# A change to a kernel

A Trainium2 kernel in raw Bass. Each change is traced through the code before it is run; then its result is given, and at the end why.

## The inputs

From the reference program:

~~~python
D_MODEL = 2048
BATCH = 1
SEQ = 128
DEPTH = 2
DEC_BATCH = 1
DEC_SEQ = 128
PAST_LEN = 128
GRID_W = 64
N_MIXERS = 2
NA_HEADS = 16
NA_HEAD_DIM = D_MODEL // NA_HEADS
NA_WIN_ROWS = 8
NA_WIN_COLS = 16
GLA_HEADS = 4
GLA_KEY_DIM = D_MODEL // 2
GLA_VAL_DIM = D_MODEL
GLA_DK = GLA_KEY_DIM // GLA_HEADS
GLA_DV = GLA_VAL_DIM // GLA_HEADS
GLA_GATE_RANK = 16
GLA_GATE_NORM = 16.0
GLA_CHUNK = 64
D_FF = 4 * D_MODEL
ROPE_THETA = 10000.0
EPS = 1e-6
ATTN_Q_BLOCK = 128
N_NA_LAYERS = (DEPTH + 1) // 2
N_GLA_LAYERS = DEPTH // 2
NEG_INF = -1e30
kernel_name = 'hybrid_natten_gla_diffusion_step'
_drawn_inputs = setup_inputs
def setup_inputs(seed: int = 0) -> dict:
    key = jax.random.key(seed)
    ks = jax.random.split(key, 24)
    nrm = lambda k, shape, s: jax.random.normal(k, shape, jnp.float32) * s
    d = D_MODEL
    return {
        'x_prompt': nrm(ks[0], (BATCH, SEQ, d), 1.0),
        'x_sample': nrm(ks[1], (DEC_BATCH, DEC_SEQ, d), 1.0),
        'cache_na_k': nrm(ks[2], (DEC_BATCH, N_NA_LAYERS, NA_HEADS, PAST_LEN, NA_HEAD_DIM), 1.0),
        'cache_na_v': nrm(ks[3], (DEC_BATCH, N_NA_LAYERS, NA_HEADS, PAST_LEN, NA_HEAD_DIM), 1.0),
        'state_gla': nrm(ks[4], (DEC_BATCH, N_GLA_LAYERS, 2, GLA_HEADS, GLA_DK, GLA_DV), 1.0),
        'c': nrm(ks[5], (DEC_BATCH, d), 1.0),
        'c_ctx': nrm(ks[6], (d,), 1.0),
        'w_ada': nrm(ks[7], (DEPTH, d, 6 * d), 0.5 * d ** -0.5),
        'b_ada': nrm(ks[8], (DEPTH, 6 * d), 0.01),
        'norm_g': 1.0 + nrm(ks[9], (DEPTH, 4, d), 0.01),
        'w_qkv_na': nrm(ks[10], (N_NA_LAYERS, d, 3 * d), d ** -0.5),
        'w_o_na': nrm(ks[11], (N_NA_LAYERS, d, d), d ** -0.5),
        'rpb_na': nrm(ks[12], (N_NA_LAYERS, NA_HEADS, 2 * NA_WIN_ROWS - 1, 2 * NA_WIN_COLS - 1), 0.1),
        'w_qkvg_gla': nrm(ks[13], (N_GLA_LAYERS, d, 2 * GLA_KEY_DIM + 2 * GLA_VAL_DIM), d ** -0.5),
        'w_a1_gla': nrm(ks[14], (N_GLA_LAYERS, 2, d, GLA_GATE_RANK), d ** -0.5),
        'w_a2_gla': nrm(ks[15], (N_GLA_LAYERS, 2, GLA_GATE_RANK, GLA_KEY_DIM), GLA_GATE_RANK ** -0.5),
        'b_a_gla': nrm(ks[16], (N_GLA_LAYERS, 2, GLA_KEY_DIM), 0.1),
        'g_head_gla': 1.0 + nrm(ks[17], (N_GLA_LAYERS, GLA_DV), 0.01),
        'w_o_gla': nrm(ks[18], (N_GLA_LAYERS, GLA_VAL_DIM, d), GLA_VAL_DIM ** -0.5),
        'w1_mlp': nrm(ks[19], (DEPTH, d, D_FF), d ** -0.5),
        'w2_mlp': nrm(ks[20], (DEPTH, D_FF, d), D_FF ** -0.5),
    }
def setup_inputs(seed=0):
    import zlib
    import numpy as np
    out = dict(_drawn_inputs(seed))
    spreads = {}
    factors = {'state_gla': 15.741,
     'norm_g': 3.66,
     'rpb_na': 4.019,
     'g_head_gla': 64.0,
     'cache_na_k': 8.0,
     'cache_na_v': 8.0}
    for name, (base, spread) in spreads.items():
        noise = np.random.default_rng([zlib.crc32(name.encode()), seed]).standard_normal(out[name].shape)
        drawn = base * np.exp(spread * noise) if base else spread * noise
        out[name] = __import__('jax').numpy.asarray(drawn.astype(out[name].dtype))
    for name, factor in factors.items():
        out[name] = (out[name] * factor).astype(out[name].dtype)
    return out
~~~

## The kernel

This version passes the check below. Parts that the changes do not touch are left out, as marked.

~~~python
import concourse.bass as bass
from concourse import mybir
from contextlib import ExitStack
import numpy as np
P = 128
D = 2048
KC = D // P
TOK = 128
T2 = 2 * TOK
FF = 4 * D
HID_GROUPS = FF // D
ADA = 6 * D
UNIT_ROWS = 1024
UKC = UNIT_ROWS // P
UC = 256
UNIT = UKC * UC
NA_H = 16
# ... lines 18 to 20 left out
LINE = 2 * GRID_W - 1
N_DR = 3
GLA_H = 4
DK = 256
DV = 512
KEY = GLA_H * DK
CHUNK = 64
# ... lines 28 to 47 left out
    after = [s > t, s < t]
# ... lines 49 to 58 left out
def build_program(nc, x_prompt, x_sample, cache_na_k, cache_na_v, state_gla, c, c_ctx, w_ada, b_ada, norm_g,
# ... lines 60 to 67 left out
    AX = mybir.AxisListType
    ds = bass.ds
    ctx = ExitStack()
    with ctx:
# ... lines 72 to 74 left out
        def sem(name):
            if name not in sems:
                sems[name] = ctx.enter_context(nc.semaphore(name))
            return sems[name]
        with nc.sbuf_tensor("HID", [P, KC, 2 * T2], f32r) as HID:
            pass
        SCR = sb("SCR", [P, 3 * KC * T2])
        with nc.sbuf_tensor("HM", [P, KC, 2 * T2], f32r) as HM:
            pass
        TMP = sb("TMP", [P, 2 * KC * T2])
        X = sb("X", [P, 2, D])
# ... lines 86 to 90 left out
        BASE = sb("BASE", [P, P + 2])
        ONES = sb("ONES", [P, P])
        MODT = sb("MODT", [P, 2 * ADA_BLOCKS, 2])
# ... lines 94 to 97 left out
        GS = sb("GS", [P, 64])
        GAIN = sb("GAIN", [P, KC, 2])
        WINM = sb("WINM", [P, P])
        EPSC = sb("EPSC", [P, 1])
        ONEC = sb("ONEC", [P, 1])
        IDENT = BASE[:, 0:P]
        SEL = BASE[:, P:P + 2]
        S4 = KC * T2
        SQ = SCR[:, 0:S4].rearrange("p (c t) -> p c t", c=KC)
        Y = SCR[:, 2 * S4:3 * S4].rearrange("p (s n) -> p s n", s=2)
        YC = 512
# ... lines 109 to 116 stand in the diff
        RPT = CB[:, 0:P]
        FLIP = WINM[:, :]
        BIAS = CB[:, :].rearrange("p (h k) -> p h k", h=NA_H)
# ... lines 120 to 123 left out
        rpb_pad = nc.dram_tensor("rpb_pad", [N_DR, NA_H, LINE], f32, kind="Internal").ap()
        FC = 512
        FG = FC // P
        FIRST = [x.rearrange("p (c n) -> p c n", c=4) for x in (
            ADW[:, 0, :], ADW[:, 1, :], SCR[:, 2 * S4:2 * S4 + UNIT], SCR[:, 2 * S4 + UNIT:3 * S4])]
        FIRST_ROW = [CB[:, 0:FC], CB[:, FC:2 * FC]]
        FB = 6
        FN = FB * P
# ... lines 132 to 135 left out
        M_WO0 = M_QKV0 + 3 * D // UC
        M_MLP0 = M_WO0 + D // UC
        MLP_SLABS = 2 * HID_GROUPS * D // UC
        M_QKV1 = M_MLP0 + MLP_SLABS
        M_WO1 = M_QKV1 + 3 * D // UC
        M_MLP1 = M_WO1 + D // UC
        M_END = M_MLP1 + MLP_SLABS
        NB = D // UC // 2
# ... lines 144 to 157 left out
        bank_free = sem("bank_free")
# ... lines 159 to 166 left out
        sel_done = sem("sel_done")
        mod_done = sem("mod_done")
        square_done = sem("square_done")
# ... lines 170 to 176 stand in the diff
        xn_ready = sem("xn_ready")
        mod_x = sem("mod_x")
        mod_xs = sem("mod_xs")
# ... lines 180 to 183 left out
        SELB = psum[5]
        YB = [psum[0:2], psum[6:8]]
        GAIN_TB = psum[2]
# ... lines 187 to 192 stand in the diff
        gain_ready, gain_turned, gain_row = sem("gain_ready"), sem("gain_turned"), sem("gain_row")
        gain_stored, gain_in, y_gained = sem("gain_stored"), sem("gain_in"), sem("y_gained")
        diag_ready = sem("diag_ready")
        prompt_turned, sample_turned = sem("prompt_turned"), sem("sample_turned")
        prompt_xn, sample_xn = sem("prompt_xn"), sem("sample_xn")
        def out_units(g, n, a, per):
            if a is None:
# ... lines 200 to 205 stand in the diff
        SLABS = len(ORDER)
        LAST = SLABS - 1
        TAIL = NA_H - 2
        SLAB_OF = {kind: r for r, kind in enumerate(ORDER)}
# ... lines 210 to 212 left out
        OQ = SCR[:, 0:S4].rearrange("p (h t) -> p h t", h=NA_H)
        O_HI = HIDF[:, S4:2 * S4].rearrange("p (c t) -> p c t", c=KC)
        O_LO = HIDF[:, 0:S4].rearrange("p (c t) -> p c t", c=KC)
        RING = SCR[:, 2 * S4:3 * S4]
# ... lines 217 to 224 left out
        MAXES, NEGMAX, ROWSUM, RECIP = (
# ... lines 226 to 240 left out
        def attention_tensor(pe, unit, feature_body, token_body, ada_rows, ada_select):
            mm, turn = nc.tensor.matmul, nc.tensor.transpose
            def keys(h):
                j, p = h // 2, h % 2
                pe.wait_ge(bank_free, na_evacuated("K", j))
# ... lines 246 to 276 left out
            def outputs(h):
                j, p = h // 2, h % 2
                pe.wait_ge(probt_ready, NA_H if h >= TAIL else h + 1)
                pe.wait_ge(bank_free, na_evacuated("V", j))
# ... lines 281 to 327 left out
        def attention_scalar(act, split_hi, ada_row):
            actv = nc.scalar.activation
            def turned_keys(h):
# ... lines 331 to 334 left out
                actv(KCT[p], KEYS_B[h][:, 0:P], ACT.Copy).then_inc(kct_ready, 1)
                if p == 0 and j:
                    act.wait_ge(newk_out, 16 * j)
                actv(NEWK[:, DH * p:DH * p + DH], KEYS_B[h][:, P:2 * P], ACT.Copy).then_inc(newk_staged, 1)
            def exps(h):
                p = h % 2
                act.wait_ge(negmax_ready, h + 1)
                actv(PROB[h][:, 0:P], SCORE_B[h][:, 0:P], ACT.Exp, bias=NEGMAX[p][:, 0:1], scale=NA_SCALE,
                     accum_out=ROWSUM[p][:, 0:1])
                actv(PROB[h][:, P:3 * P], SCORE_B[h][:, P:3 * P], ACT.Exp, bias=NEGMAX[p][:, 1:2], scale=NA_SCALE,
                     accum_out=ROWSUM[p][:, 1:2]).then_inc(exp_done, 1)
            def turned_probs(h):
# ... lines 347 to 351 left out
                actv(PROBT[h], PROBT_B[h][:, 0:3 * P], ACT.Copy).then_inc(probt_ready, 1)
            def o_hi(q):
                act.wait_ge(o_copied, 4 * q + 4)
                actv(O_HI[:, 4 * q:4 * q + 4, :], OQ[:, 4 * q:4 * q + 4, :], ACT.Copy).then_inc(sem("o_hi"), 1)
# ... lines 356 to 375 left out
        def attention_vector(dve, split_lo, evacuate, ada_mod, halves):
            ts, tt = nc.vector.tensor_scalar, nc.vector.tensor_tensor
            def maxima(h):
# ... lines 379 to 381 left out
                nc.vector.reduce_max(MAXES[p][:, 1:2], SCORE_B[h][:, P:3 * P], AX.X).then_inc(sem("maxed"), 1)
                dve.wait_ge(sem("maxed"), h + 1)
                ts(NEGMAX[p], MAXES[p], -NA_SCALE, None, ALU.mult).then_inc(negmax_ready, 1)
            def normalise(h):
# ... lines 386 to 390 left out
                ts(PROB[h][:, P:3 * P], PROB[h][:, P:3 * P], RECIP[p][:, 1:2], None, ALU.mult).then_inc(probs_ready, 1)
            def copy_out(h):
                dve.wait_ge(o_done, h + 1)
                ts(OQ[:, h, :], OUT_B[h], 1.0, None, ALU.mult).then_inc(o_copied, 1)
            def o_lo(q):
                dve.wait_ge(sem("o_hi"), q + 1)
                h = slice(4 * q, 4 * q + 4)
                tt(O_LO[:, h, :], OQ[:, h, :], O_HI[:, h, :].bitcast(f32), ALU.subtract).then_inc(h_ready, 1)
# ... lines 399 to 485 left out
        R_QK, R_ITEM, R_G = D // UC, D // UC + 2, 2 * D // UC
# ... lines 487 to 507 left out
        def gla_tensor(pe, unit, body):
# ... lines 509 to 549 left out
            def inner(n):
# ... lines 551 to 553 left out
                for d in range(2):
                    for j in range(2):
                        at = DK * d + P * j
                        mm(ATT_B[:, P * d:P * d + P], KDEC[:, at:at + P], QDEC[:, at:at + P], start=(j == 0),
                           stop=(j == 1))
                for d in range(2):
                    keys = slice(CHUNK * d, CHUNK * d + CHUNK)
                    q = CHUNK * (1 - d)
                    for j in range(2):
                        at = DK * d + P * j + q
# ... lines 564 to 588 left out
            def turn_out(h):
# ... lines 590 to 594 left out
                for k in range(4 * h, 4 * h + 4):
                    bank = OUT_TB[2 * (h % 2) + (k % 4) // 2]
                    for s in range(2):
                        at = T2 * (k % 2) + TOK * s
# ... lines 599 to 640 left out
        def gla_scalar(act, split_hi):
            actv = nc.scalar.activation
# ... lines 643 to 667 left out
            def gate_silu(g):
                cols = slice(UC * g, UC * g + UC)
# ... lines 670 to 719 left out
        def gla_vector(dve, link, split_lo, evacuate):
            ts, tt, stt = nc.vector.tensor_scalar, nc.vector.tensor_tensor, nc.vector.scalar_tensor_tensor
# ... lines 722 to 725 left out
            def gate(n):
# ... lines 727 to 729 left out
                for d in range(2):
                    at = CHUNK - 1 + d
# ... lines 732 to 772 left out
            def fold(h):
                for t in range(2):
                    cols = slice(DV * h, DV * h + DV)
# ... lines 776 to 778 left out
            def multiply(g):
                cols = slice(UC * g, UC * g + UC)
# ... lines 781 to 792 left out
            def to(r):
# ... lines 794 to 797 left out
                cols = slice(UC * (r - R_G), UC * (r - R_G) + UC)
# ... lines 799 to 834 left out
        def gla_pool(pool):
            tt = nc.gpsimd.tensor_tensor
            linked = [0]
            def link(ins):
                linked[0] += 1
                ins.then_inc(sem("pool_own"), 1)
                pool.wait_ge(sem("pool_own"), linked[0])
# ... lines 842 to 862 left out
            def rotate(i):
                pool.wait_ge(bank_free, slab_evacuated(R_QK + 2 * i + 1))
                for x in range(2):
                    pairs = QKB[i % 2][:, x, 1, :].rearrange("p (h x n) -> p h x n", h=2, x=2)
                    x1, x2 = pairs[:, :, 0, :], pairs[:, :, 1, :]
# ... lines 868 to 891 left out
        def _(sp):
            def load_slab(m, w, row, col):
                for u in range(2):
                    sp.wait_ge(lo_done, m * 2 + u + 1)
                    src = w[ds(row + u * UNIT_ROWS, UNIT_ROWS), ds(col, UC)].rearrange("(c p) n -> p c n", p=P)
                    sp.dma_start(RAW[:, u, :].rearrange("p (c n) -> p c n", c=UKC), src).then_inc(raw_in[u], 16)
            def load_ada(a, layer, col):
                for u in range(2):
                    sp.wait_ge(ada0_used if u == 0 else ada_done, a + 1)
                    src = w_ada[layer, u * UNIT_ROWS:(u + 1) * UNIT_ROWS, ds(col, UC)] \
# ... lines 902 to 909 left out
            def load_out(m0, n, w, row, parts=range(4), ada=None):
                for x in parts:
                    sp.wait_ge(lo_done, m0 * 2 + (4 * n + x + 1))
                    src = w[ds(row + x * YC, YC), YC * n:YC * n + YC].rearrange("(c p) n -> p c n", p=P)
# ... lines 914 to 917 left out
            def load_first(t):
                j, shift = t // 2, t % 2
                col = (1 - shift) * D + FC * j
                for v in range(4):
                    if t:
                        sp.wait_ge(first_used, 4 * (t - 1) + v + 1)
                    src = w_ada[0, 4 * P * v:4 * P * (v + 1), col:col + FC].rearrange("(c p) n -> p c n", p=P)
                    sp.dma_start(FIRST[v], src).then_inc(first_in[v], 16)
            def load_first_weights(j):
                m = j + 1
                for u in range(2):
                    sp.wait_ge(lo_done, m * 2 + u + 1)
                    row = FC * j + 2 * P * u
                    src = wq0[row:row + 2 * P, 0:FN].rearrange("(c p) n -> p c n", p=P)
                    sp.dma_start(RAW[:, u, 0:FU].rearrange("p (c n) -> p c n", c=2), src).then_inc(raw_in[u], 16)
            sp.sem_inc(raw_in[0], 16)
            sp.sem_inc(raw_in[1], 16)
# ... lines 935 to 943 left out
            for s, x in enumerate((x_prompt, x_sample)):
                sp.dma_start(X[:, s, :], x[0]).then_inc(sem("x_in"), 16)
# ... lines 946 to 999 left out
            for q in range(8):
                s, cols = q % 2, slice(YC * (q // 2), YC * (q // 2) + YC)
                sp.wait_ge(x_ready, 8 * 3 + q + 1)
                sp.dma_start((y_prompt, y_sample)[s][0, :, cols], X[:, s, cols]).then_inc(sem("y_out"), 16)
            sp.wait_ge(sem("y_out"), 8 * 16)
        @block.tensor
        def _(pe):
            mm = nc.tensor.matmul
            pe.sem_inc(unit0_used, 3)
            pe.sem_inc(block_done, 6)
            pe.sem_inc(ada0_used, 1 + A_QKV0)
            pe.sem_inc(ada_done, 1 + A_QKV0)
            pe.sem_inc(sel_done, A_QKV0)
            def unit(m, s, u, body, quarter=None, between=None):
# ... lines 1014 to 1017 left out
                for b in range(2):
                    if u == 0:
                        pe.wait_ge(bank_free, m * 2 + b + 1)
# ... lines 1021 to 1032 left out
            def features_out(act):
                def body(bank, hi, lo, b, kc, k, first, last):
                    cols = slice(P * b, P * b + P)
# ... lines 1036 to 1082 left out
            def out_unit(m0, n, x, act):
                pe.wait_ge(lo_done, m0 * 2 + (4 * n + x + 3))
# ... lines 1085 to 1098 left out
            def turn_gain(m0, f):
                pe.wait_ge(gain_ready, f + 1)
                pe.wait_ge(bank_free, m0 * 2 + 4)
                mm(GAIN_TB[0:2 * KC, 0:P], GAIN[:, :, :].rearrange("p k b -> p (k b)"), IDENT, start=True,
                   stop=True).then_inc(gain_turned, 1)
            def out_slab(m0, n, act, waits, between, f=None):
                pe.wait_ge(bank_free, evacuated(m0, n - 2, 1) if n > 1 else m0 * 2 + 2)
                for x in range(4):
                    waits(x)
                    out_unit(m0, n, x, act)
                    between(n, x)
                    if f is not None and n == 0 and x == 1:
                        turn_gain(m0, f)
            def one_ada(a, extra=0):
                def between(n, x):
                    if a is None:
# ... lines 1115 to 1117 left out
                    elif n == 0 and extra:
                        unit_at = a + 1
                    else:
                        return
# ... lines 1122 to 1134 stand in the diff
                            k = 4 * g + j
                            end = mm(bank[:, P * j:P * j + P], X[:, b, P * k:P * k + P], DIAG[:, b, :], start=True,
                                     stop=True)
# ... lines 1138 to 1141 left out
            for a, n in enumerate(rows):
                end = nc.tensor.transpose(psum[7][:, off:off + n], SMALL[0:n, a, :], IDENT[0:n, 0:n])
# ... lines 1144 to 1160 left out
            def first_select(t):
# ... lines 1162 to 1164 left out
                at = 2 * FG * (t % 2)
# ... lines 1166 to 1169 left out
            def first_unit(j, u):
# ... lines 1171 to 1174 left out
                for c in range(2):
                    kc = FG * j + 2 * u + c
                    for b in range(FB):
                        cols = slice(P * b, P * b + P)
# ... lines 1179 to 1241 left out
        def _(act):
            actv = nc.scalar.activation
            def split_hi(m, s, n=UNIT, units=range(2)):
                for u in units:
# ... lines 1246 to 1250 left out
                    actv(WHI[:, 2 * s + u, 0:n], RAW[:, u, 0:n], ACT.Copy).then_inc(hi_done, 1)
            def ada_row(a):
                act.wait_ge(ada_done, a + 2)
                actv(MROW[:, :], ROWB[:, 0:UC], ACT.Copy).then_inc(row_ready, 1)
            def round_hidden(k, i, s):
                for b in range(2):
                    act.wait_ge(square_done, k + b + 1)
                    actv(HID[:, ds(i * 4 + (2 * s + b), 1), 0:T2].rearrange("p o t -> p (o t)"), RELU[:, b, :],
                         ACT.Copy).then_inc(hid_hi, 1)
            def step(m, s, ada=None, hidden=None, prefetch=True):
                if prefetch:
                    split_hi(m + 1, 1 - s)
                if ada is not None:
                    ada_row(ada)
                if hidden is not None:
                    round_hidden(*hidden)
            def stream(m, bodies, ada, a=0, start=0):
# ... lines 1268 to 1280 stand in the diff
                if f is not None and n:
                    out_squares(m0, f, n - 1)
                for a in ada[:1]:
                    ada_row(a)
                if not last:
# ... lines 1286 to 1306 stand in the diff
                    for k in range(4 * g, 4 * g + 4):
                        at = P * (k % 4)
                        end = actv(SQ[:, k, 0:TOK], bank[:, at:at + P], ACT.Identity, bias=MODT[:, shift + k, 0:1],
                                   scale=GAIN[:, k, 0:1])
                    end.then_inc(mod_x, 1)
                    modulated_hi(f, g)
            def modulate_group(f, shift, g):
                act.wait_ge(xn_ready, 4 * f + g + 1)
                for k in range(4 * g, 4 * g + 4):
                    end = actv(SQ[:, k, 0:TOK], SQ[:, k, 0:TOK], ACT.Identity,
                               bias=MODT[:, shift + k, 0:1], scale=GAIN[:, k, 0:1])
                end.then_inc(mod_x, 1)
                modulated_hi(f, g)
            def modulated_hi(f, g):
                act.wait_ge(mod_x, 4 * f + g + 1)
                act.wait_ge(mod_xs, 4 * f + g + 1)
                actv(HM[:, 4 * g:4 * g + 4, 0:T2], SQ[:, 4 * g:4 * g + 4, :], ACT.Copy).then_inc(hm_hi, 1)
            act.wait_ge(sem("ones_set"), 3)
            act.wait_ge(sem("small_turned"), 1)
            actv(NGT[:, :], psum[7][:, 0:P], ACT.Copy).then_inc(sem("gains_ready"), 1)
            actv(BT[:, :], psum[7][:, P:P + 2 * ADA_BLOCKS], ACT.Copy).then_inc(sem("biases_ready"), 1)
            actv(CC, psum[7][:, P + 2 * ADA_BLOCKS:P + 2 * ADA_BLOCKS + 2 * KC], ACT.Copy).then_inc(
                sem("cond_copied"), 1)
# ... lines 1330 to 1336 stand in the diff
                     ACT.Copy).then_inc(prompt_xn, 1)
            act.sem_inc(row_ready, A_QKV0)
            act.sem_inc(hi_done, 2)
            def first_row(t):
# ... lines 1341 to 1343 left out
                actv(FIRST_ROW[t % 2], FIRST_ROWB[:, :], ACT.Copy).then_inc(first_copied, 1)
# ... lines 1345 to 1348 left out
                modulate_group(0, 0, j)
            split_hi(M_REST, 1)
# ... lines 1351 to 1359 stand in the diff
                per = 2 * NB if last else GU
                if last:
# ... lines 1362 to 1366 left out
            def mlp_group(g, layer, m, a, per, complete=False, last=False):
                with act.Fori(0, NB) as i:
                    for s in range(2):
                        slab = g * (4 * NB) + i * 2 + (m + s)
                        ada = g * per + i + a if s == 0 and a is not None else None
                        step(slab, s, ada, (g * KC + i * 4 + (layer * HID_GROUPS * KC + 2 * s), i, s))
                m0 = g * (4 * NB) + (m + 2 * NB)
                f = 2 * layer + 1 if complete else None
# ... lines 1375 to 1395 stand in the diff
            ts = nc.vector.tensor_scalar
            own = sem("dve_own")
            count = [0]
            def link(ins):
                count[0] += 1
                ins.then_inc(own, 1)
                dve.wait_ge(own, count[0])
            dve.sem_inc(lo_done, 4)
            dve.sem_inc(bank_free, 10)
            dve.sem_inc(mod_done, 1 + A_QKV0)
            dve.sem_inc(hid_done, 2)
            def split_lo(m, s, n=UNIT, units=range(2)):
                for u in units:
                    dve.wait_ge(hi_done, m * 2 + u + 1)
                    tt(WLO[:, 2 * s + u, 0:n], RAW[:, u, 0:n], WHI[:, 2 * s + u, 0:n].bitcast(f32),
                       ALU.subtract).then_inc(lo_done, 1)
            def ada_mod(a, bank=SELB):
                dve.wait_ge(sel_done, a + 1)
                tt(MODT[:, ds(a * 2, 2), :], bank[:, 0:4].rearrange("p (b s) -> p b s", b=2),
                   BT[:, ds(a * 2, 2)].unsqueeze(2).broadcast_to([P, 2, 2]),
                   ALU.add).then_inc(mod_done, 1)
            def evacuate(m, s, how):
                for b in range(2):
                    dve.wait_ge(block_done, m * 2 + b + 5)
                    how(MAIN[2 * s + b], b).then_inc(bank_free, 1)
# ... lines 1421 to 1432 left out
            def halves(dst, bank):
                return nc.vector.reduce_sum(dst, bank.rearrange("p (h t) -> p t h", h=2), AX.X)
            def to_blocks(dst, first):
                return lambda i, s: lambda bank, b: halves(
                    dst[:, ds(i * 4 + (first + 2 * s + b), 1), :].rearrange("p o t -> p (o t)"), bank)
            def to_tokens(dst, col):
                return lambda i, s: lambda bank, b: ts(
                    dst[:, b, ds(i * (2 * UC) + (col + s * UC), UC)], bank[:, 0:UC], 1.0, None, ALU.mult)
# ... lines 1441 to 1462 stand in the diff
                    split_lo(m + 2, 0)
                for b in range(2):
                    bank, y = YB[n % 2][b][:, :], Y[:, b, YC * n:YC * n + YC]
                    dve.wait_ge(block_done, m * 2 + b + 7)
                    if add:
                        end = tt(y, bank, y, ALU.add)
# ... lines 1469 to 1480 stand in the diff
                link(ts(GAIN[:, :, :], MODT[:, first:first + KC, :], plus, None, ALU.add))
                link(tt(GAIN[:, :, :], GAIN[:, :, :],
                        ng.unsqueeze(2).broadcast_to([P, KC, 2]), ALU.mult))
# ... lines 1484 to 1513 stand in the diff
                        end = ts(SQ[:, k, TOK:T2], bank[:, at:at + P], GAIN[:, k, 1:2], MODT[:, shift + k, 1:2],
# ... lines 1515 to 1522 stand in the diff
                             ALU.mult, ALU.add)
                end.then_inc(mod_xs, 1)
            def modulated_lo(f, g):
                q = slice(4 * g, 4 * g + 4)
                dve.wait_ge(hm_hi, 4 * f + g + 1)
                tt(HM[:, q, T2:2 * T2], SQ[:, q, :], HM[:, q, 0:T2].bitcast(f32), ALU.subtract).then_inc(h_ready, 1)
            dve.wait_ge(sem("cond_exp"), 1)
            link(nc.vector.memset(CS[:, :, :], 0.0))
            link(ts(CE, CE, 1.0, None, ALU.add))
# ... lines 1532 to 1538 stand in the diff
                   ALU.mult).then_inc(sample_xn, 1)
            dve.wait_ge(sample_xn, 4)
            dve.wait_ge(sem("biases_ready"), 1)
            dve.wait_ge(sem("gains_ready"), 1)
            def first_modt(t):
                j, shift = t // 2, t % 2
                first = (1 - shift) * KC + FG * j
                at = 2 * FG * (t % 2)
                dve.wait_ge(first_sel, t + 1)
                tt(MODT[:, first:first + FG, :], FIRST_SELB[:, at:at + 2 * FG].rearrange("p (b s) -> p b s", b=FG),
                   BT[:, first:first + FG].unsqueeze(2).broadcast_to([P, FG, 2]), ALU.add).then_inc(first_mod, 1)
                dve.wait_ge(first_mod, t + 1)
            for j in range(4):
# ... lines 1552 to 1557 left out
                dve.sem_inc(xn_ready, 1)
                modulate_sample(j, 0)
                modulated_lo(0, j)
            split_lo(M_REST, 1)
            dve.wait_ge(block_done, 4 + 2 * M_REST)
            for b in (2, 3, 0, 1):
                halves(OQ[:, b, :], psum[b][:, :]).then_inc(bank_free, 1)
# ... lines 1565 to 1569 left out
                dve.wait_ge(newv_out[j], 16 * (NA_H // 4))
            dve.wait_ge(mod_done, A_WO0 + 1)
            gain_post(0, 0, 1, 2)
# ... lines 1573 to 1580 stand in the diff
                    with dve.Fori(0, 1) as g:
                        mlp_group(g, layer, m, a, per)
                with dve.Fori(1 if last else 0, HID_GROUPS - 1) as g:
# ... lines 1584 to 1587 left out
            def mlp_group(g, layer, m, a, per, complete=False, last=False):
# ... lines 1589 to 1592 left out
                for n in range(YN):
                    out_slab(g * (4 * NB) + (m + 2 * NB), n, True, out_units(g, n, a, per),
                             2 * layer + 1 if complete else None, last and n == YN - 1)
            def hidden_body(g, i, layer, m, a, per):
                for s in range(2):
# ... lines 1598 to 1602 left out
                    for b in range(2):
                        dve.wait_ge(hid_done, k + b + 1)
                        dve.wait_ge(block_done, slab * 2 + b + 5)
                        halves(RELU[:, b, :], MAIN[2 * s + b]).then_inc(bank_free, 1)
                    if ada is not None:
                        ada_mod(ada)
                    for b in range(2):
                        dve.wait_ge(bank_free, slab * 2 + b + 5)
                        nc.vector.scalar_tensor_tensor(RELU[:, b, :], RELU[:, b, :], 0.0, RELU[:, b, :], ALU.max,
                                                       ALU.mult).then_inc(square_done, 1)
                    for b in range(2):
                        dve.wait_ge(hid_hi, k + b + 1)
                        tt(hid[b][:, T2:2 * T2], RELU[:, b, :], hid[b][:, 0:T2].bitcast(f32),
                           ALU.subtract).then_inc(hid_done, 1)
            def output_base(m):
                return m + 4 * NB * (HID_GROUPS - 1) + 2 * NB
# ... lines 1619 to 1626 stand in the diff
            dve.wait_ge(mod_done, A_WO1 + 1)
            gain_post(2, 1, 1, 2)
# ... lines 1629 to 1639 stand in the diff
            nc.gpsimd.memset(EPSC[:, :], EPS).then_inc(sem("ones_set"), 1)
            nc.gpsimd.memset(ONEC[:, :], 1.0).then_inc(sem("ones_set"), 1)
            pool.wait_ge(first_sel, 8)
# ... lines 1643 to 1653 left out
            for qr in range(2):
                for kr in range(2):
                    src = bass.AP(rpb_pad.tensor, (qr + kr) * NA_H * LINE,
                                  [[1, GRID_W], [LINE, NA_H], [1, GRID_W]])
                    pool.dma_start(BIAS[GRID_W * qr:GRID_W * qr + GRID_W, :, GRID_W * kr:GRID_W * kr + GRID_W],
                                   src).then_inc(sem("bias_in"), 16)
            pool.wait_ge(sem("bias_in"), 64)
            pool.wait_ge(sem("window_in"), 16)
            nc.gpsimd.tensor_tensor(BIAS, BIAS, WINM[:, :].unsqueeze(1).broadcast_to([P, NA_H, P]), ALU.add).then_inc(
# ... lines 1663 to 1665 left out
            def load_gain(f):
# ... lines 1667 to 1669 left out
                for b in range(2):
                    pool.dma_start(GAINY[f][:, b, :], gain_rows[f, b:b + 1, :].partition_broadcast(P)).then_inc(
# ... lines 1672 to 1676 left out
            nc.gpsimd.memset(SCR[:, 2 * S4:3 * S4], 0.0).then_inc(y_zero, 1)
# ... lines 1678 to 1684 left out
            nc.gpsimd.memset(SCR[:, 2 * S4:3 * S4], 0.0).then_inc(y_zero, 1)
# ... lines 1686 to 1710 left out
~~~

## The check

Each version is built for the chip and then run in the instruction-level simulator with its race detector on. The run must end, and the outputs must be finite and agree with the reference within bounds. A version can fail by a data race, a semaphore race, a deadlock, NaN or inf, wrong values, a read of memory that it has not written, or a refusal by the build. The simulator fills memory that was never written with NaN and refuses most reads of bytes that still belong to an earlier tile.

## Change 1, to the kernel above

~~~diff
--- before.py
+++ after.py
@@ -109,8 +109,11 @@
         YN = D // YC
         JUNK = SCR[:, S4:S4 + 2 * YC].rearrange("p (b n) -> p b n", b=2)
         DIAG = SCR[:, S4 + 1024:S4 + 1280].rearrange("p (s n) -> p s n", s=2)
-        YSQ, XSQ, SUMS, STD = GS[:, 32:40], GS[:, 40:48], GS[:, 48:50], GS[:, 50:52]
-        YR, XR = GS[:, 52:54], GS[:, 54:56]
+        YY, XX, GG2, XG = range(4)
+        ACC = GS[:, 32:64].rearrange("p (q b n) -> p q b n", q=4, b=2)
+        SUMS = GS[:, 0:8].rearrange("p (q b) -> p q b", q=4)
+        STD, YR, XR = GS[:, 8:10], GS[:, 10:12], GS[:, 12:14]
+        SUM1, SUM2, SUM3, XSUM = (GS[:, 14 + 2 * q:16 + 2 * q] for q in range(4))
         SMALL = SCR[:, S4 + 8 * T2:S4 + 8 * T2 + 4 * P].rearrange("p (a n) -> p a n", a=4)
         CE = SCR[:, S4 + 10 * T2:S4 + 10 * T2 + 32]
         CC = SCR[:, S4 + 11 * T2:S4 + 11 * T2 + 32]
@@ -170,7 +173,13 @@
         hid_hi = sem("hid_hi")
         hid_done = sem("hid_done")
         h_ready = sem("h_ready")
-        x_sq, y_sq = sem("x_sq"), sem("y_sq")
+        squared, crossed = sem("squared"), sem("crossed")
+        SQUARES = [("x", -1, n, b) for n in range(4) for b in range(2)]
+        for f in range(4):
+            parts = ("y0", "x0", "y1", "x1", "y2", "x2", "g0", "g1", "x3", "g2")
+            SQUARES += [(x, f, int(n), b) for x, n in parts for b in range(2) if x == "y" or f < 3]
+            SQUARES += [(x, f, 3, b) for b in range(2) for x in "yg" if x == "y" or f < 3]
+        SQUARED = {key: number + 1 for number, key in enumerate(SQUARES)}
         sumsq = sem("sumsq")
         std_ready = sem("std_ready")
         x_ready = sem("x_ready")
@@ -187,6 +196,8 @@
         PROMPT_TB, SAMPLE_TB = [psum[4], psum[6]], [psum[5], psum[7]]
         GAIN_ROW = WINM[0:2 * KC, :]
         GAINY = [x[:, 0:S4].rearrange("p (b n) -> p b n", b=2) for x in (TMP, TMP, SCR, TMP)]
+        XJUNK = [x[:, S4 + 4 * YC:S4 + 6 * YC].rearrange("p (b n) -> p b n", b=2) for x in (TMP, TMP, SCR)]
+        YG3 = [x[:, S4 + 6 * YC:S4 + 8 * YC].rearrange("p (b n) -> p b n", b=2) for x in (TMP, TMP, SCR, TMP)]
         YJUNK = [x[:, S4:S4 + 2 * YC].rearrange("p (b n) -> p b n", b=2) for x in (TMP, TMP, SCR, TMP)]
         gain_rows = nc.dram_tensor("gain_rows", [4, 2, D], f32, kind="Internal").ap()
         EVAC_INCS = (2, 2, 3, 1)
@@ -200,6 +211,8 @@
                 return ()
             first = g * per + (a + NB + n + (per - 2 * NB if n else 0))
             return (first, g * per + (a + NB + 1)) if n == 0 and per > 2 * NB else (first,)
+        def gained(f, b, n):
+            return YG3[f][:, b, :] if n == YN - 1 else Y[:, b, YC * n:YC * n + YC]
         def evacuated(m0, n, b):
             return m0 * 2 + (4 + 2 * sum(EVAC_INCS[:n]) + EVAC_INCS[n] * (b + 1))
         ORDER = [(x, j) for j in range(3) for x in "KV"] + [(x, j) for j in range(3, NA_H // 2) for x in "QKV"]
@@ -1122,13 +1135,18 @@
                     (ada_select if x % 2 else ada_rows)(unit_at)
                 return between
             def turn_norm(f):
-                pe.wait_ge(diag_ready, f + 1)
+                if f == 0:
+                    pe.wait_ge(diag_ready, 1)
                 for g in range(4):
                     if f == 0:
                         banks, used = (MAIN[g % 2], MAIN[2 + g % 2]), (prompt_xn, sample_xn)
                     else:
                         banks, used = (PROMPT_TB[g % 2], SAMPLE_TB[g % 2]), (mod_x, mod_xs)
                     for b, (bank, done, turned) in enumerate(zip(banks, used, (prompt_turned, sample_turned))):
+                        if f and g == 0:
+                            pe.wait_ge(diag_ready, 2 * f + b)
+                        if f:
+                            pe.wait_ge(x_ready, 8 * (f - 1) + 2 * g + b + 1)
                         if g >= 2:
                             pe.wait_ge(done, 4 * f + g - 1)
                         for j in range(4):
@@ -1268,13 +1286,36 @@
                 with act.Fori(start, bodies) as i:
                     for s in range(2):
                         step(i * 2 + (m + s), s, i * ada + (a + s) if s < ada else None)
+            def square(x, f, n, b):
+                at = SQUARED[x, f, n, b]
+                row = {"x": XX, "y": YY, "g": GG2}[x]
+                junk = JUNK if f < 0 else YJUNK[f]
+                if at > 2:
+                    act.wait_ge(squared, at - 2)
+                if x == "x":
+                    src = X[:, b, YC * n:YC * n + YC]
+                elif x == "y":
+                    src = Y[:, b, YC * n:YC * n + YC]
+                else:
+                    src = gained(f, b, n)
+                    act.wait_ge(y_gained, 8 * f + 2 * n + b + 1)
+                actv(junk[:, at % 2, :], src, ACT.Square, accum_out=ACC[:, row, b, n:n + 1]).then_inc(squared, 1)
             def out_squares(m0, f, n):
                 for b in range(2):
                     act.wait_ge(bank_free, evacuated(m0, n, b))
-                    if n:
-                        act.wait_ge(y_sq, 8 * f + 2 * (n - 1) + b + 1)
-                    actv(YJUNK[f][:, b, :], Y[:, b, YC * n:YC * n + YC], ACT.Square,
-                         accum_out=YSQ[:, YN * b + n:YN * b + n + 1]).then_inc(y_sq, 1)
+                    square("y", f, n, b)
+            def more_squares(f, parts):
+                if f is not None and f < 3:
+                    for x, n in parts:
+                        for b in range(2):
+                            square(x, f, int(n), b)
+            def last_squares(m0, f):
+                more_squares(f, ("x3", "g2"))
+                for b in range(2):
+                    act.wait_ge(bank_free, evacuated(m0, YN - 1, b))
+                    square("y", f, YN - 1, b)
+                    if f < 3:
+                        square("g", f, YN - 1, b)
             def out_slab(m0, n, ada=(), f=None, last=False):
                 m = m0 + 2 * n
                 split_hi(m + 1, 1)
@@ -1286,21 +1327,22 @@
                     split_hi(m + 2, 0)
                 for a in ada[1:]:
                     ada_row(a)
-            def norm_squares(f):
-                for q in range(8):
-                    n, b = q // 2, q % 2
-                    if f:
-                        act.wait_ge(x_ready, 8 * (f - 1) + q + 1)
-                    if n:
-                        act.wait_ge(x_sq, 8 * f + q - 1)
-                    actv(JUNK[:, b, :], X[:, b, YC * n:YC * n + YC], ACT.Square,
-                         accum_out=XSQ[:, YN * b + n:YN * b + n + 1]).then_inc(x_sq, 1)
-                norm_std(2 * f)
-            def norm_std(r):
+                if n:
+                    more_squares(f, (("x0",), ("x1",), ("x2", "g0", "g1"))[n - 1])
+            def start_squares():
+                for n in range(YN):
+                    for b in range(2):
+                        square("x", -1, n, b)
+                norm_std(0, SUMS[:, XX, :])
+            def norm_std(r, sums):
                 act.wait_ge(sumsq, r + 1)
-                actv(STD, SUMS, ACT.Sqrt, bias=EPSC[:, :], scale=1.0 / D).then_inc(std_ready, 1)
+                actv(STD, sums, ACT.Sqrt, bias=EPSC[:, :], scale=1.0 / D).then_inc(std_ready, 1)
+            def both_stds(f):
+                norm_std(2 * f + 1, SUMS[:, YY, :])
+                norm_std(2 * f + 2, XSUM)
             def modulate(f, layer, j):
                 shift = ADA_BLOCKS * layer + KC * j
+                act.wait_ge(sem("pre_gain"), f)
                 for g in range(4):
                     act.wait_ge(prompt_turned, 4 * f + g + 1)
                     bank = PROMPT_TB[g % 2]
@@ -1330,7 +1372,7 @@
             act.wait_ge(sem("cond_copied"), 1)
             actv(CE, CC, ACT.Exp, scale=-1.0).then_inc(sem("cond_exp"), 1)
             act.wait_ge(sem("x_in"), 2 * 16)
-            norm_squares(0)
+            start_squares()
             for g in range(4):
                 act.wait_ge(prompt_turned, g + 1)
                 actv(SQ[:, 4 * g:4 * g + 4, 0:TOK], MAIN[g % 2][:, :].rearrange("p (c t) -> p c t", c=4),
@@ -1351,9 +1393,8 @@
             attention_scalar(act, split_hi, ada_row)
             for n in range(YN):
                 out_slab(M_WO0, n, (A_WO0 + n,), 0)
-            out_squares(M_WO0, 0, YN - 1)
-            norm_std(1)
-            norm_squares(1)
+            last_squares(M_WO0, 0)
+            both_stds(0)
             modulate(1, 0, 3)
             def mlp(layer, m, a, last):
                 first = 1 if last else 0
@@ -1375,21 +1416,19 @@
                 for n in range(YN):
                     out_slab(m0, n, out_units(g, n, a, per), f, last and n == YN - 1)
                 if complete:
-                    out_squares(m0, f, YN - 1)
+                    last_squares(m0, f)
             mlp(0, M_MLP0, A_MLP0, False)
-            norm_std(3)
-            norm_squares(2)
+            both_stds(1)
             modulate(2, 1, 0)
             stream(M_QKV1, NB, 2, A_QKV1)
             gla_scalar(act, split_hi)
             for n in range(YN):
                 out_slab(M_WO1, n, (A_WO1 + n,), 2)
-            out_squares(M_WO1, 2, YN - 1)
-            norm_std(5)
-            norm_squares(3)
+            last_squares(M_WO1, 2)
+            both_stds(2)
             modulate(3, 1, 3)
             mlp(1, M_MLP1, A_MLP1, True)
-            norm_std(7)
+            norm_std(7, SUMS[:, YY, :])
         @block.vector
         def _(dve):
             tt = nc.vector.tensor_tensor
@@ -1441,22 +1480,33 @@
             def store_gain(f):
                 dve.wait_ge(gain_turned, f + 1)
                 ts(GAIN_ROW, GAIN_TB[0:2 * KC, 0:P], 1.0, None, ALU.mult).then_inc(gain_row, 1)
-            def gain_y(f, n):
+            def gain_y(f, n, b):
+                y = Y[:, b, YC * n:YC * n + YC]
                 dve.wait_ge(gain_in, 32 * (f + 1))
-                for b in range(2):
-                    y = Y[:, b, YC * n:YC * n + YC]
-                    dve.wait_ge(y_sq, 8 * f + 2 * n + b + 1)
-                    tt(y, y, GAINY[f][:, b, YC * n:YC * n + YC], ALU.mult).then_inc(y_gained, 1)
+                if n < YN - 1:
+                    dve.wait_ge(squared, SQUARED["y", f, n, b])
+                tt(gained(f, b, n), y, GAINY[f][:, b, YC * n:YC * n + YC], ALU.mult).then_inc(y_gained, 1)
+            def cross(f, n, b):
+                at = 8 * f + 2 * n + b + 1
+                dve.wait_ge(y_gained, at)
+                if n:
+                    dve.wait_ge(crossed, at - 2)
+                nc.vector.scalar_tensor_tensor(XJUNK[f][:, b, :], gained(f, b, n), 1.0, X[:, b, YC * n:YC * n + YC], ALU.mult,
+                                               ALU.mult, accum_out=ACC[:, XG, b, n:n + 1]).then_inc(crossed, 1)
             def out_slab(m0, n, add, ada=(), f=None, last=False):
                 m = m0 + 2 * n
                 split_lo(m + 1, 1)
                 if f is not None:
                     if n == 0:
                         store_gain(f)
-                    if n == 2:
-                        gain_y(f, 0)
                     if n >= 2:
-                        gain_y(f, n - 1)
+                        for x in (range(2) if n == 2 else (2,)):
+                            for b in range(2):
+                                gain_y(f, x, b)
+                    if n == 3 and f < 3:
+                        for x in range(3):
+                            for b in range(2):
+                                cross(f, x, b)
                 for a in ada[:1]:
                     ada_mod(a)
                 if not last:
@@ -1469,12 +1519,19 @@
                     else:
                         end = ts(y, bank, 1.0, None, ALU.mult)
                     end.then_inc(bank_free, EVAC_INCS[n])
+                    if f is not None and n == YN - 1:
+                        dve.wait_ge(bank_free, evacuated(m0, n, b))
+                        gain_y(f, n, b)
+                        if f < 3:
+                            cross(f, n, b)
                 for a in ada[1:]:
                     ada_mod(a)
-            def norm_rstd(r, sums, dst):
-                nc.vector.reduce_sum(SUMS, sums.rearrange("p (b n) -> p b n", b=2), AX.X).then_inc(sumsq, 1)
+            def rstd(r, dst):
                 dve.wait_ge(std_ready, r + 1)
                 link(nc.vector.reciprocal(dst, STD))
+            def diag():
+                for b in range(2):
+                    ts(DIAG[:, b, :], IDENT, XR[:, b:b + 1], None, ALU.mult).then_inc(diag_ready, 1)
             def gain(layer, norm, mod, plus):
                 first = ADA_BLOCKS * layer + KC * mod
                 ng = NGT[:, (4 * layer + norm) * KC:(4 * layer + norm + 1) * KC]
@@ -1484,30 +1541,40 @@
             def gain_post(f, layer, norm, mod):
                 gain(layer, norm, mod, 0.0)
                 dve.sem_inc(gain_ready, 1)
-            def residual(r, m0):
-                f = r // 2
-                dve.wait_ge(bank_free, evacuated(m0, YN - 1, 1))
-                gain_y(f, YN - 1)
-                dve.wait_ge(y_sq, 8 * f + 8)
-                norm_rstd(r, YSQ, YR)
-                dve.wait_ge(y_gained, 8 * f + 8)
-                for n in range(YN):
-                    for b in range(2):
-                        cols = slice(YC * n, YC * n + YC)
-                        nc.vector.scalar_tensor_tensor(X[:, b, cols], Y[:, b, cols], YR[:, b:b + 1], X[:, b, cols],
-                                                       ALU.mult, ALU.add).then_inc(x_ready, 1)
-            def norm_diag(r):
-                dve.wait_ge(x_sq, 4 * r + 8)
-                norm_rstd(r, XSQ, XR)
+            def post_norm(f, m0):
+                dve.wait_ge(squared, SQUARED["g" if f < 3 else "y", f, YN - 1, 1])
+                if f < 3:
+                    dve.wait_ge(crossed, 8 * f + 8)
+                    nc.vector.reduce_sum(SUMS, ACC, AX.X).then_inc(sumsq, 1)
+                else:
+                    nc.vector.reduce_sum(SUMS[:, YY, :], ACC[:, YY], AX.X).then_inc(sumsq, 1)
+                rstd(2 * f + 1, YR)
+            def residual(f, n):
                 for b in range(2):
-                    end = ts(DIAG[:, b, :], IDENT, XR[:, b:b + 1], None, ALU.mult)
-                end.then_inc(diag_ready, 1)
-            def pre_norm(r, f, layer, norm, mod):
+                    dve.wait_ge(y_gained, 8 * f + 2 * n + b + 1)
+                    x = X[:, b, YC * n:YC * n + YC]
+                    nc.vector.scalar_tensor_tensor(x, gained(f, b, n), YR[:, b:b + 1], x, ALU.mult, ALU.add).then_inc(
+                        x_ready, 1)
+            def sum_of_stream(f):
+                link(tt(SUM1, SUMS[:, GG2, :], YR, ALU.mult))
+                link(nc.vector.scalar_tensor_tensor(SUM2, SUMS[:, XG, :], 2.0, SUM1, ALU.mult, ALU.add))
+                link(tt(SUM3, SUM2, YR, ALU.mult))
+                link(tt(XSUM, SUM3, SUMS[:, XX, :], ALU.add))
+                ts(XSUM, XSUM, 0.0, None, ALU.max).then_inc(sumsq, 1)
+            def both_norms(f, m0, layer, norm, mod):
+                post_norm(f, m0)
+                sum_of_stream(f)
+                residual(f, 0)
+                rstd(2 * f + 2, XR)
+                diag()
                 gain(layer, norm, mod, 1.0)
-                norm_diag(r)
+                dve.sem_inc(sem("pre_gain"), 1)
+                residual(f, 1)
                 shift = ADA_BLOCKS * layer + KC * (mod - 1)
                 for g in range(4):
-                    dve.wait_ge(sample_turned, 4 * f + g + 1)
+                    if g + 2 < YN:
+                        residual(f, g + 2)
+                    dve.wait_ge(sample_turned, 4 * (f + 1) + g + 1)
                     bank = SAMPLE_TB[g % 2]
                     for k in range(4 * g, 4 * g + 4):
                         at = P * (k % 4)
@@ -1515,8 +1582,8 @@
                                  ALU.mult, ALU.add)
                     end.then_inc(mod_xs, 1)
                     if g:
-                        modulated_lo(f, g - 1)
-                modulated_lo(f, 3)
+                        modulated_lo(f + 1, g - 1)
+                modulated_lo(f + 1, 3)
             def modulate_sample(g, shift):
                 for k in range(4 * g, 4 * g + 4):
                     end = ts(SQ[:, k, TOK:T2], SQ[:, k, TOK:T2], GAIN[:, k, 1:2], MODT[:, shift + k, 1:2],
@@ -1532,7 +1599,12 @@
             link(nc.vector.reciprocal(CE, CE))
             tt(CS[:, :, 0:2], CC.rearrange("p (s c) -> p c s", s=2), CE.rearrange("p (s c) -> p c s", s=2),
                ALU.mult).then_inc(sem("cond_ready"), 1)
-            norm_diag(0)
+            dve.wait_ge(squared, 8)
+            nc.vector.reduce_sum(SUMS[:, XX, :], ACC[:, XX], AX.X).then_inc(sumsq, 1)
+            rstd(0, XR)
+            for b in range(2):
+                end = ts(DIAG[:, b, :], IDENT, XR[:, b:b + 1], None, ALU.mult)
+            end.then_inc(diag_ready, 1)
             for g in range(4):
                 dve.wait_ge(sample_turned, g + 1)
                 ts(SQ[:, 4 * g:4 * g + 4, TOK:T2], MAIN[2 + g % 2][:, :].rearrange("p (c t) -> p c t", c=4), 1.0, None,
@@ -1573,8 +1645,7 @@
             for n in range(YN):
                 out_slab(M_WO0, n, False, (A_WO0 + n,), 0)
             dve.wait_ge(mod_done, A_MLP0 + 1)
-            residual(1, M_WO0)
-            pre_norm(2, 1, 0, 2, 4)
+            both_norms(0, M_WO0, 0, 2, 4)
             def mlp(layer, m, a, last):
                 per = 2 * NB if last else GU
                 if last:
@@ -1619,8 +1690,7 @@
             dve.wait_ge(y_zero, 1)
             mlp(0, M_MLP0, A_MLP0, False)
             dve.wait_ge(mod_done, A_QKV1 + 1)
-            residual(3, output_base(M_MLP0))
-            pre_norm(4, 2, 1, 0, 1)
+            both_norms(1, output_base(M_MLP0), 1, 0, 1)
             gla_low_rank_vector(dve)
             stream(M_QKV1, NB, to_tokens(VG, 0), 2, A_QKV1)
             gla_vector(dve, link, split_lo, evacuate)
@@ -1629,11 +1699,12 @@
             for n in range(YN):
                 out_slab(M_WO1, n, False, (A_WO1 + n,), 2)
             dve.wait_ge(mod_done, A_MLP1 + 1)
-            residual(5, M_WO1)
-            pre_norm(6, 3, 1, 2, 4)
+            both_norms(2, M_WO1, 1, 2, 4)
             dve.wait_ge(y_zero, 2)
             mlp(1, M_MLP1, A_MLP1, True)
-            residual(7, output_base(M_MLP1))
+            post_norm(3, output_base(M_MLP1))
+            for n in range(YN):
+                residual(3, n)
         @block.gpsimd
         def _(pool):
             nc.gpsimd.memset(ONES[:, :], 1.0).then_inc(sem("ones_set"), 1)
~~~

### Trace

1. The diff in order:
 - GS is recarved: ACC at 32:64, SUMS 0:8, STD 8:10, YR 10:12, XR 12:14, SUM1 to XSUM 14:22.
 - `squared` and `crossed` replace `x_sq` and `y_sq`; the SQUARED table numbers the squares.
 - XJUNK and YG3 are added in TMP or SCR; `gained` picks YG3 for n = 3.
 - PE `turn_norm` gets per-half `diag_ready` and per-block `x_ready` waits.
 - ACT gets `square`, `more_squares`, `last_squares`, `both_stds` and a `pre_gain` wait.
 - DVE gets `gain_y` per half, `cross`, `rstd`, `diag`, `post_norm`, `residual` per block, `sum_of_stream` and `both_norms`.
 - Start-up and call sites follow.

2. Sizes. ACC has 4·2·4 = 32 columns, ending exactly at 64. XSUM is `14 + 2 * q` with q = 3, so 20:22. TMP holds 2·16·256 = 8192 floats and S4 = 4096. YJUNK is 4096:5120, XJUNK 6144:7168, YG3 7168:8192. In SCR (f = 2), DIAG is 5120:5376 and Y begins at 8192, so nothing printed overlaps. The remaining users of GS, and whether any sits in 56:64, are in omitted lines.

3. Does the table match ACT's order? f = -1 gives 1..8. For f = 0 the table has y0 9,10; x0 11,12; y1 13,14; x1 15,16; y2 17,18; x2 19,20; g0 21,22; g1 23,24; x3 25,26; g2 27,28; then y3b0 29, g3b0 30, y3b1 31, g3b1 32. ACT at n = 1 issues y0 then x0; at n = 2 y1, x1; at n = 3 y2, x2, g0, g1; `last_squares` issues x3, g2, then y and g alternating by b. For f = 3 only the eight y entries remain, and `more_squares` returns. Every number matches; "x0" unpacks into two characters.

4. Junk slots use `at % 2` with `wait_ge(squared, at - 2)`. Number 9 waits 7; number 32 waits 30, the previous user of slot 0. The writes to a slot are ordered.

5. Can DVE overwrite Y under a square? For n < 3, `gain_y` waits for SQUARED["y", f, n, b] before writing in place. For n = 3 it writes YG3, so the y square and the multiply both only read Y. The g squares wait `8 * f + 2 * n + b + 1`; gains are issued n0b0, n0b1, n1b0 and so on, so the count is exact. Bank evacuation is waited for: `evacuated(m0, 3, 0)` is base + 4 + 14 + 1 = 19, and b = 1 gives 20, meeting the increment of 1.

6. Deadlock in the slabs? DVE at n = 2 needs y1. ACT reaches it after y0, the ada row, its next split and x0, and none of these needs a DVE step later than n = 1. DVE at n = 3 needs y2, which ACT issues after x1. g0 and g1 need gains made at DVE n = 2; g2 needs one made at n = 3; g3 one made after evacuation. No cycle appears.

7. `cross` at n = 0 has no `crossed` wait, and later blocks wait `at - 2`, the last user of the same XJUNK half. It reads `gained` after y_gained and X before any residual. `post_norm` waits `crossed` 8f + 8 and the last square (32 for f = 0), so `reduce_sum(SUMS, ACC, AX.X)` sees all 32 entries, which were all written in that f. Start-up and f = 3 reduce only XX and only YY, so no unwritten ACC row is read.

8. Algebra: SUM1 = gg·r, SUM2 = 2·xg + SUM1, SUM3 = SUM2·r, XSUM = SUM3 + xx. This is the sum of (x + r·g)². Each step is linked, which matters because the Trainium skill's VectorE page says DRAIN does not make a same-engine read-after-write safe. The fp32 cancellation is small at these scales, and the max with 0 bars a negative root.

9. sumsq runs 1; 2, 3; 4, 5; 6, 7; 8. `norm_std(r)` waits r + 1 for r = 0, 1, 2, ..., 7. STD is rewritten for 2f + 2 only after the XSUM increment, which follows the linked reciprocal into YR. Both engines advance alternately.

10. diag_ready is 1 at start, then two more each time: 2, 3; 4, 5; 6, 7. PE waits 2f + b for f = 1..3, that is 2, 3 to 6, 7. PE block g reads X columns 512g and waits 8(f-1) + 2g + b + 1, the exact number `residual` gives n = g. With residual 0 and 1 before the loop, 2 at g = 0 and 3 at g = 1, PE g = 2 needs x_ready for block 2 and the g = 0 modulations, both reachable.

11. Has ACT lost ordering by dropping its x_ready wait? Its next x squares come after `modulate`, where prompt_turned follows PE's x_ready waits for all four blocks. That closes the read of X. GAIN now changes after diag, so diag_ready no longer covers it; `gain` ends in a link and then `sem_inc(sem("pre_gain"), 1)`, and ACT waits f. MODT is covered by the same edge.

12. HM shares TMP's bytes. Group g of HM covers 2048g to 2048g + 2048, so YG3[0] and YG3[1] lie in group 3. `residual(f, 3)` reads them at g = 1. ACT's group 3 write needs mod_x and mod_xs of g = 3, behind PE's wait on x_ready of block 3. GAINY in groups 0 and 1 is read before x_ready, and YJUNK in group 2 is finished before sumsq. For f = 2, SQ overwrites GAINY only after all gains, and DIAG misses YG3.

13. PSUM: turn banks 4 to 7 include YB[1] = 6, 7, but diag comes after the evacuation of n = 3. Residuals now run beside the transposes and touch SBUF only. Omitted pool lines decide when Y's bytes are reused; a printed `y_zero` gates the next DVE use after f = 0 and f = 2. Their waits cannot be judged.

14. New operand form: a VectorE `scalar_tensor_tensor` with `accum_out`, fp32 in SBUF. The skill's VectorE page treats an accumulator output as a main instruction plus an accumulator read. It does not say which operation accumulates for this builder; addition is what the name suggests, and a different one would give wrong values.

15. Forecast: counts, slots and lifetimes agree in every printed place. The riskiest new access is the late read of YG3 inside HM's bytes, closed by `pe.wait_ge(x_ready, 8 * (f - 1) + 2 * g + b + 1)` ahead of group 3's modulation. Left over are the accumulator semantics and the omitted users of GS and of Y's region. A pass is expected.

Verdict before the run: it passes the check (chance of passing: 80 in 100).

### Result

The version passed the check.

## Why change 1 passed

A near version failed with a data race:

~~~text
RaceCondition: Single-core race (core 0)
READ(GAIN) without proper synchronization with prior op WRITE(GAIN) which is DVE instruction #345, but this READ is only synchronized with DVE instructions through #342.
Prior Instruction I-14185 : DVE TensorTensor wait:S[dve_own]>=21 out=[dt.float32@GAIN_set:[[32, 128], [1, 32]]] in=[dt.float32@GAIN_set:[[32, 128], [1, 32]], dt.float32@NGT_set+32:[[128, 128], [1, 16], [0, 2]]] op=AluOpType.mult  update:S[dve_own]++1
[cut]
~~~

From that version to this one:

~~~diff
--- before.py
+++ after.py
@@ -1343,4 +1343,5 @@
             def modulate(f, layer, j):
                 shift = ADA_BLOCKS * layer + KC * j
+                act.wait_ge(sem("pre_gain"), f)
                 for g in range(4):
                     act.wait_ge(prompt_turned, 4 * f + g + 1)
@@ -1568,4 +1569,5 @@
                 diag()
                 gain(layer, norm, mod, 1.0)
+                dve.sem_inc(sem("pre_gain"), 1)
                 residual(f, 1)
                 shift = ADA_BLOCKS * layer + KC * (mod - 1)
~~~

The easiest place to break was GAIN in the first modulation group. `both_norms` now calls `diag()` before `gain(layer, norm, mod, 1.0)`, while the old `pre_norm` called `gain` first, so `diag_ready` used to cover GAIN.

For the prompt half, PE at g = 0 waits only `diag_ready` 2f and `x_ready` 8(f-1) + 1. DVE issues both of those increments before it writes GAIN. ACT could therefore pass `prompt_turned` and read `scale=GAIN[:, k, 0:1]` too early.

In this version the second GAIN write is linked, `dve.sem_inc(sem("pre_gain"), 1)` follows it, and `act.wait_ge(sem("pre_gain"), f)` stands ahead of all groups. The counts are 1, 2, 3 for f = 1, 2, 3.

The near version lacks exactly these two lines. Its message names the DVE multiply into GAIN as #345 and says the read is ordered only through #342. That fits the first DIAG write as #342, then the second DIAG write, the add and the multiply. The numbering is likely, since the message prints only the multiply.

The deciding rule is the message's: a read must be synchronised with the prior write of the same bytes. In the kernel before the change, the order `gain` then `norm_diag` gave that edge.

The trace in hindsight. The forecast was right. Step 11 decided it: "GAIN now changes after diag, so diag_ready no longer covers it", closed by the `pre_gain` pair. Two supporting sentences are wrong without changing the verdict. Step 2 says that nothing printed overlaps in SCR, but `XJUNK[2]` at 6144:7168 shares bytes with `SMALL` at 6144:6656, `CE` at 6656:6688 and `CC` at 6912:6944; their printed uses are all at start-up, so the lifetimes are apart. Step 11 closes ACT's later read of X by `prompt_turned` alone, but that increment for g = 3 follows only PE's wait on `x_ready` 8(f-1) + 7, the prompt half. The sample half of block 3 is covered by ACT's wait on `mod_xs` in `modulated_hi`, which DVE raises after `sample_turned` and so after PE's wait on 8(f-1) + 8. The recount agrees on square numbers 9 to 32, the bank count 19 and 20, `diag_ready` 2 to 7, and YG3 at 7168:8192 inside group 3 of HM.

Steps 2 and 13 left the other users of GS and the reuse of Y's bytes to omitted lines, and step 14 took addition from the name `accum_out`. The pass settles all three for the simulator only; a chip run is not run.

To carry over. When a reordering moves a write behind the semaphore increment that used to publish it, trace the first consumer group on the other engine and find a new increment that follows the completed write.
